# Low-rank gate projection accumulated group by group from the scaled tokens, with the shift term added afterwards

A Trainium2 kernel in Tile, reviewed for correctness before it was run.

## The reference

~~~python
import jax, jax.numpy as jnp
from jax import lax
import numpy as np
D_MODEL = 2048
BATCH = 1
SEQ = 256
DEPTH = 1
GRID_W = 64
CTX_LEN = 256
HEAD_DIM = 128
N_Q_HEADS = 16
N_KV_HEADS = 4
Q_PER_KV = N_Q_HEADS // N_KV_HEADS
WINDOW = 128
BLOCK = 128
ROPE_THETA = 10000.0
GLA_HEADS = 4
GLA_DK = D_MODEL // 2 // GLA_HEADS
GLA_DV = D_MODEL // GLA_HEADS
GLA_LOWRANK = 16
GLA_GATE_NORM = 16.0
GLA_CHUNK = 64
D_FF = 5632
CONV_W = 3
EPS = 1e-6
ATTN_WIDTH = N_Q_HEADS * HEAD_DIM
KV_WIDTH = N_KV_HEADS * HEAD_DIM
GLA_K_WIDTH = GLA_HEADS * GLA_DK
GLA_V_WIDTH = GLA_HEADS * GLA_DV
IN_SPLITS = (ATTN_WIDTH, KV_WIDTH, KV_WIDTH, GLA_K_WIDTH, GLA_K_WIDTH, GLA_V_WIDTH, GLA_V_WIDTH,
             GLA_LOWRANK, GLA_LOWRANK, D_MODEL, D_MODEL)
IN_WIDTH = sum(IN_SPLITS)
kernel_name = "hybrid_swa_gla_convffn_prefix_dit"
def rms_norm(x, g):
    xf = x.astype(jnp.float32)
    y = xf * lax.rsqrt(jnp.mean(xf * xf, axis=-1, keepdims=True) + EPS)
    return (y * g.astype(jnp.float32)).astype(x.dtype)
def modulate(x, g, shift, scale):
    return rms_norm(x, g) * (1 + scale) + shift
def split_heads(a, n_heads):
    return a.reshape(*a.shape[:-1], n_heads, -1)
def axial_rope_angles(n):
    rows = n // GRID_W
    row = jnp.repeat(jnp.arange(rows), GRID_W)
    col = jnp.tile(jnp.arange(GRID_W), rows)
    n_freq = HEAD_DIM // 4
    inv = ROPE_THETA ** (-jnp.arange(n_freq, dtype=jnp.float32) / n_freq)
    ang = jnp.concatenate([row[:, None] * inv, col[:, None] * inv], axis=-1)
    return jnp.cos(ang), jnp.sin(ang)
def apply_rope(x, cos, sin):
    half = HEAD_DIM // 2
    x1, x2 = x[..., :half].astype(jnp.float32), x[..., half:].astype(jnp.float32)
    c, s = cos[None, :, None, :], sin[None, :, None, :]
    return jnp.concatenate([x1 * c - x2 * s, x2 * c + x1 * s], axis=-1).astype(x.dtype)
def gqa_scores(q5, k):
    return jnp.einsum("bqhgd,bkhd->bhgqk", q5, k).astype(jnp.float32) * (HEAD_DIM ** -0.5)
def attend_with_sink(parts, sink_g):
    sink_b = sink_g[None, :, :, None]
    m = sink_b
    for s, _ in parts:
        m = jnp.maximum(m, s.max(axis=-1))
    denom = jnp.exp(sink_b - m)
    out = None
    for s, val in parts:
        p = jnp.exp(s - m[..., None])
        denom = denom + p.sum(axis=-1)
        o = jnp.einsum("bhgqk,bkhd->bqhgd", p, val.astype(jnp.float32))
        out = o if out is None else out + o
    return out / jnp.transpose(denom, (0, 3, 1, 2))[..., None]
def windowed_attention(q, k, v, k_ctx, v_ctx, sink):
    B, n = q.shape[:2]
    nb = n // BLOCK
    span = BLOCK + 2 * WINDOW
    pad = ((0, 0), (WINDOW, WINDOW), (0, 0), (0, 0))
    kp, vp = jnp.pad(k, pad), jnp.pad(v, pad)
    qb = jnp.swapaxes(q.reshape(B, nb, BLOCK, N_KV_HEADS, Q_PER_KV, HEAD_DIM), 0, 1)
    sink_g = sink.reshape(N_KV_HEADS, Q_PER_KV).astype(jnp.float32)
    s_ctx_all = None
    def block(args):
        qi, i = args
        start = i * BLOCK
        kw = lax.dynamic_slice_in_dim(kp, start, span, axis=1)
        vw = lax.dynamic_slice_in_dim(vp, start, span, axis=1)
        qpos = start + jnp.arange(BLOCK)
        kpos = start - WINDOW + jnp.arange(span)
        valid = ((jnp.abs(qpos[:, None] - kpos[None, :]) <= WINDOW)
                 & (kpos >= 0)[None, :] & (kpos < n)[None, :])
        s_lat = jnp.where(valid, gqa_scores(qi, kw), -jnp.inf)
        s_ctx = gqa_scores(qi, k_ctx)
        return attend_with_sink([(s_lat, vw), (s_ctx, v_ctx)], sink_g)
    o = lax.map(block, (qb, jnp.arange(nb)))
    return jnp.swapaxes(o, 0, 1).reshape(B, n, ATTN_WIDTH).astype(q.dtype)
def context_attention(q, k, v, sink):
    B, L = q.shape[:2]
    q5 = q.reshape(B, L, N_KV_HEADS, Q_PER_KV, HEAD_DIM)
    sink_g = sink.reshape(N_KV_HEADS, Q_PER_KV).astype(jnp.float32)
    o = attend_with_sink([(gqa_scores(q5, k), v)], sink_g)
    return o.reshape(B, L, ATTN_WIDTH).astype(q.dtype)
def gla_chunked(q, k, v, g, s0):
    B, T, H, _ = q.shape
    dv = v.shape[-1]
    nc = T // GLA_CHUNK
    def to_chunks(a):
        return jnp.transpose(a.reshape(B, nc, GLA_CHUNK, H, a.shape[-1]), (1, 0, 3, 2, 4)).astype(jnp.float32)
    causal = jnp.tril(jnp.ones((GLA_CHUNK, GLA_CHUNK), dtype=bool))[..., None]
    def step(S, inp):
        qc, kc, vc, gc = inp
        b = jnp.cumsum(gc, axis=2)
        b_last = b[:, :, -1:]
        o_inter = jnp.einsum("bhcd,bhde->bhce", qc * jnp.exp(b), S)
        rel = jnp.where(causal, b[:, :, :, None, :] - b[:, :, None, :, :], -jnp.inf)
        A = jnp.einsum("bhtd,bhsd,bhtsd->bhts", qc, kc, jnp.exp(rel))
        o = o_inter + jnp.einsum("bhts,bhse->bhte", A, vc)
        S = (jnp.exp(b_last[:, :, 0])[..., None] * S
             + jnp.einsum("bhsd,bhse->bhde", kc * jnp.exp(b_last - b), vc))
        return S, o
    S, o = lax.scan(step, s0, (to_chunks(q), to_chunks(k), to_chunks(v), to_chunks(g)))
    o = jnp.transpose(o, (1, 0, 3, 2, 4)).reshape(B, T, H, dv)
    return o.astype(v.dtype), S
def gla_final_state(k, v, g):
    b = jnp.cumsum(g.astype(jnp.float32), axis=1)
    w = jnp.exp(b[:, -1:] - b)
    return jnp.einsum("bthd,bthe->bhde", k.astype(jnp.float32) * w, v.astype(jnp.float32))
def flip(a):
    return a[:, ::-1]
def context_gla(q, k, v, gf, gb, need_out):
    if need_out:
        s0 = jnp.zeros((q.shape[0], GLA_HEADS, GLA_DK, GLA_DV), jnp.float32)
        of, sf = gla_chunked(q, k, v, gf, s0)
        ob, sb = gla_chunked(flip(q), flip(k), flip(v), flip(gb), s0)
        return sf, sb, of + flip(ob)
    return gla_final_state(k, v, gf), gla_final_state(flip(k), flip(v), flip(gb)), None
def latent_gla(q, k, v, gf, gb, sf, sb):
    of, _ = gla_chunked(q, k, v, gf, sf)
    ob, _ = gla_chunked(flip(q), flip(k), flip(v), flip(gb), sb)
    return of + flip(ob)
def project_heads(h, w_in, q_norm, k_norm, w_gate_f, b_gate_f, w_gate_b, b_gate_b):
    offs = np.cumsum(IN_SPLITS)[:-1].tolist()
    qa, ka, va, qb, kb, vb, rb, lrf, lrb, gate_a, gate_b = jnp.split(h @ w_in, offs, axis=-1)
    qa = rms_norm(split_heads(qa, N_Q_HEADS), q_norm)
    ka = rms_norm(split_heads(ka, N_KV_HEADS), k_norm)
    va = split_heads(va, N_KV_HEADS)
    qb = split_heads(qb, GLA_HEADS) * (GLA_DK ** -0.5)
    kb = split_heads(kb, GLA_HEADS)
    vb = split_heads(vb, GLA_HEADS)
    gf = split_heads(jax.nn.log_sigmoid((lrf @ w_gate_f + b_gate_f).astype(jnp.float32)) / GLA_GATE_NORM, GLA_HEADS)
    gb = split_heads(jax.nn.log_sigmoid((lrb @ w_gate_b + b_gate_b).astype(jnp.float32)) / GLA_GATE_NORM, GLA_HEADS)
    return qa, ka, va, qb, kb, vb, rb, gf, gb, gate_a, gate_b
def merge_branches(o_attn, o_gla, rb, gate_a, gate_b, gla_norm, w_attn_o, w_gla_o, w_out):
    B, T = o_attn.shape[:2]
    y_att = o_attn @ w_attn_o
    y_gla = (rms_norm(o_gla, gla_norm).reshape(B, T, GLA_V_WIDTH) * jax.nn.silu(rb)) @ w_gla_o
    return (jax.nn.sigmoid(gate_a) * y_att + jax.nn.sigmoid(gate_b) * y_gla) @ w_out
def conv_ffn(h, w_up, conv_w, conv_b, w_down):
    T = h.shape[1]
    u = h @ w_up
    up = jnp.pad(u, ((0, 0), (CONV_W // 2, CONV_W // 2), (0, 0)))
    u = sum(up[:, j:j + T] * conv_w[j] for j in range(CONV_W)) + conv_b
    a, g = jnp.split(u, 2, axis=-1)
    return (jax.nn.silu(a) * g) @ w_down
def setup_inputs(seed: int = 0) -> dict:
    key = jax.random.key(seed)
    ks = jax.random.split(key, 24)
    D, L = D_MODEL, DEPTH
    def nrm(k, shape, s):
        return jax.random.normal(k, shape, jnp.float32) * s
    return {
        "x": nrm(ks[0], (BATCH, SEQ, D), 1.0),
        "c": nrm(ks[1], (BATCH, D), 1.0),
        "ctx": nrm(ks[2], (BATCH, CTX_LEN, D), 1.0),
        "c_ctx": nrm(ks[3], (D,), 1.0),
        "w_mod": nrm(ks[4], (L, D, 6 * D), 0.5 * D ** -0.5),
        "b_mod": nrm(ks[5], (L, 6 * D), 0.02),
        "g_mix": 1.0 + nrm(ks[6], (L, D), 0.05),
        "w_in": nrm(ks[7], (L, D, IN_WIDTH), D ** -0.5),
        "q_norm": 1.0 + nrm(ks[8], (L, HEAD_DIM), 0.05),
        "k_norm": 1.0 + nrm(ks[9], (L, HEAD_DIM), 0.05),
        "attn_sink": nrm(ks[10], (L, N_Q_HEADS), 0.5),
        "w_gate_f": nrm(ks[11], (L, GLA_LOWRANK, GLA_K_WIDTH), GLA_LOWRANK ** -0.5),
        "b_gate_f": nrm(ks[12], (L, GLA_K_WIDTH), 0.1),
        "w_gate_b": nrm(ks[13], (L, GLA_LOWRANK, GLA_K_WIDTH), GLA_LOWRANK ** -0.5),
        "b_gate_b": nrm(ks[14], (L, GLA_K_WIDTH), 0.1),
        "gla_norm": 1.0 + nrm(ks[15], (L, GLA_DV), 0.05),
        "w_attn_o": nrm(ks[16], (L, ATTN_WIDTH, D), ATTN_WIDTH ** -0.5),
        "w_gla_o": nrm(ks[17], (L, GLA_V_WIDTH, D), GLA_V_WIDTH ** -0.5),
        "w_out": nrm(ks[18], (L, D, D), D ** -0.5),
        "g_ffn": 1.0 + nrm(ks[19], (L, D), 0.05),
        "w_up": nrm(ks[20], (L, D, 2 * D_FF), D ** -0.5),
        "conv_w": nrm(ks[21], (L, CONV_W, 2 * D_FF), CONV_W ** -0.5),
        "conv_b": nrm(ks[22], (L, 2 * D_FF), 0.02),
        "w_down": nrm(ks[23], (L, D_FF, D), D_FF ** -0.5),
    }
def reference(x, c, ctx, c_ctx, w_mod, b_mod, g_mix, w_in, q_norm, k_norm, attn_sink,
              w_gate_f, b_gate_f, w_gate_b, b_gate_b, gla_norm, w_attn_o, w_gla_o, w_out,
              g_ffn, w_up, conv_w, conv_b, w_down):
    n = x.shape[1]
    cos, sin = axial_rope_angles(n)
    for l in range(DEPTH):
        last = l == DEPTH - 1
        mod_x = jnp.split((jax.nn.silu(c) @ w_mod[l] + b_mod[l])[:, None, :], 6, axis=-1)
        mod_c = jnp.split((jax.nn.silu(c_ctx) @ w_mod[l] + b_mod[l])[None, None, :], 6, axis=-1)
        proj = lambda h: project_heads(h, w_in[l], q_norm[l], k_norm[l],
                                       w_gate_f[l], b_gate_f[l], w_gate_b[l], b_gate_b[l])
        qa, ka, va, qb, kb, vb, rb, gf, gb, gate_a, gate_b = proj(modulate(x, g_mix[l], mod_x[0], mod_x[1]))
        qa, ka = apply_rope(qa, cos, sin), apply_rope(ka, cos, sin)
        cqa, cka, cva, cqb, ckb, cvb, crb, cgf, cgb, cgate_a, cgate_b = proj(
            modulate(ctx, g_mix[l], mod_c[0], mod_c[1]))
        o_attn = windowed_attention(qa, ka, va, cka, cva, attn_sink[l])
        sf, sb, o_gla_c = context_gla(cqb, ckb, cvb, cgf, cgb, need_out=not last)
        o_gla = latent_gla(qb, kb, vb, gf, gb, sf, sb)
        x = x + mod_x[2] * merge_branches(o_attn, o_gla, rb, gate_a, gate_b, gla_norm[l],
                                          w_attn_o[l], w_gla_o[l], w_out[l])
        x = x + mod_x[5] * conv_ffn(modulate(x, g_ffn[l], mod_x[3], mod_x[4]),
                                    w_up[l], conv_w[l], conv_b[l], w_down[l])
        if not last:
            o_attn_c = context_attention(cqa, cka, cva, attn_sink[l])
            ctx = ctx + mod_c[2] * merge_branches(o_attn_c, o_gla_c, crb, cgate_a, cgate_b, gla_norm[l],
                                                  w_attn_o[l], w_gla_o[l], w_out[l])
            ctx = ctx + mod_c[5] * conv_ffn(modulate(ctx, g_ffn[l], mod_c[3], mod_c[4]),
                                            w_up[l], conv_w[l], conv_b[l], w_down[l])
    return x
_drawn_inputs = setup_inputs
def setup_inputs(seed=0):
    import zlib
    import numpy as np
    out = dict(_drawn_inputs(seed))
    spreads = {}
    factors = {'b_mod': 2.771,
     'g_mix': 4.929,
     'q_norm': 8.0,
     'k_norm': 8.0,
     'attn_sink': 8.0,
     'w_gate_f': 3.885,
     'b_gate_f': 8.0,
     'w_gate_b': 4.315,
     'b_gate_b': 8.0,
     'gla_norm': 8.0,
     'g_ffn': 3.663,
     'conv_b': 8.0}
    for name, (base, spread) in spreads.items():
        noise = np.random.default_rng([zlib.crc32(name.encode()), seed]).standard_normal(out[name].shape)
        drawn = base * np.exp(spread * noise) if base else spread * noise
        out[name] = __import__('jax').numpy.asarray(drawn.astype(out[name].dtype))
    for name, factor in factors.items():
        out[name] = (out[name] * factor).astype(out[name].dtype)
    return out
~~~

## The kernel before

This version passed the check below.

Parts that the change does not touch are left out, as marked.

~~~python
from contextlib import ExitStack
import numpy as np
import concourse.bass as bass
import concourse.tile as tile
from concourse import mybir
F32 = mybir.dt.float32
F32R = mybir.dt.float32r
U8 = mybir.dt.uint8
AF = mybir.ActivationFunctionType
ALU = mybir.AluOpType
AX = mybir.AxisListType
PSUM = bass.MemoryType.PSUM
P = 128
D = 2048
T = 256
KT = D // P
HD = 128
GRID_W = 64
EPS = 1e-6
NEG = -3.0e38
QA, KA, VA, QB, KB, VB, RB = 0, 2048, 2560, 3072, 4096, 5120, 7168
LR, GA, GB = 9216, 9248, 11296
DFF = 5632
SCALE = HD ** -0.5
def layer_kernel(ctx, tc, A, out):
    nc = tc.nc
    V, S, G, PE = nc.vector, nc.scalar, nc.gpsimd, nc.tensor
    pool = lambda *a, **k: ctx.enter_context(tc.tile_pool(*a, **k))
# ... lines 29 to 40 left out
    def M(name, shape, dt=F32):
        return big.tile(shape, dt, name=name, tag="M")
    def W2(tag, name, shape, dt=F32):
        return f2.tile(shape, dt, name=name, tag=tag, bufs=F2_BUFS[tag])
    def bank(name, shape=(P, 512), side=False):
        return ps.tile(list(shape), F32, name=name, tag="side" if side else "main", bufs=3 if side else 1)
# ... lines 47 to 49 left out
    def in_order(*ins):
        for a, b in zip(ins, ins[1:]):
            tc.add_manual_dep(b, a.name, mybir.DependencyInfo(
                mybir.DependencyClass.NoSync, mybir.DependencyReason.DATA), reason="order")
    last, pin = [None], [None]
    opening = []
    def pe_seq(i):
        if opening and opening[0] is not i.ins:
            in_order(opening[0], i.ins)
# ... lines 59 to 64 left out
    def after(i):
        if pin[0] is not None:
            tc.add_manual_dep(i.ins, pin[0].name, mybir.DependencyInfo(
# ... lines 68 to 74 left out
    def load(dst, src):
# ... lines 76 to 78 left out
        elif chain:
            tc.add_manual_dep(d, chain[-1].name, mybir.DependencyInfo(
# ... lines 81 to 83 left out
    ident = cst.tile([P, P], F32, name="ident")
# ... lines 85 to 87 left out
    crow = sm.tile([32, P], F32, name="crow", tag="t128", bufs=2)
    nc.scalar.dma_start(crow[0:16, :], A["c"][0].rearrange("(k p) -> k p", p=P))
    nc.scalar.dma_start(crow[16:32, :], A["c_ctx"].rearrange("(k p) -> k p", p=P))
    sel = cst.tile([P, 34], F32, name="sel")
    G.dma_start(sel, A["k_sel"])
    ones = cst.tile([P, P], F32, name="ones")
# ... lines 94 to 99 left out
    csd = dram.tile([KT, P], F32, name="csd")
# ... lines 101 to 105 left out
    def columns(name, parts, eng=G, put=None):
        rows = sm.tile([P, P], F32, name="rows", tag="t128", bufs=2)
# ... lines 108 to 112 left out
        t = cst.tile([P, n], F32, name=name)
# ... lines 114 to 159 left out
    def wload(src):
        n = src.shape[0] // P
        raw = wr.tile([P, 2, 512], F32, name="raw", tag="raw")
# ... lines 163 to 170 left out
    def wsplit_raw(raw, n=2):
        with tc.high_priority():
            hi = wh.tile([P, 2, 512], F32R, name="whi", tag="whi")
            lo = wh.tile([P, 2, 512], F32R, name="wlo", tag="wlo")
# ... lines 175 to 184 left out
    def proj_nat(w, r0, c0, kts, lhs, evac, by_tile=False, mid=None):
        banks = [acc.tile([P, 512], F32, name="acc", tag="acc") for _ in lhs]
# ... lines 187 to 217 left out
    def proj_T(w, c0, kts, rhs, evac, mid=None):
        n = len(rhs)
        per = 2 // n
        banks = [acc.tile([P, 512], F32, name="acc", tag="acc") for _ in range(4 // per)]
        for k0 in kts[::2]:
# ... lines 223 to 225 left out
            for part in range(2):
                if part:
                    (mid or midway)()
                for f in range(4):
                    for k in range(nk):
                        kt = k0 + k
                        w_ = (lo if part else hi)[:, k, f * P:(f + 1) * P]
                        for i, r in enumerate(rhs):
# ... lines 234 to 238 left out
                            if part == 0:
                                mm(o, w_, alo, start=False, stop=False, skip_group_check=True)
        for i in range(len(banks)):
            evac(i, banks[i])
    def proj_pair(w, c0, kts, pair, banks, evac):
        for k0 in kts[::2]:
            tick()
            nk = min(2, kts[-1] + 1 - k0)
            hi, lo = wsplit(w[k0 * P:(k0 + nk) * P, c0:c0 + 512])
            for f in range(4):
                for k in range(nk):
                    mm(banks[f], hi[:, k, f * P:(f + 1) * P], pair(k0 + k),
                                  start=(k0 + k == kts[0]), stop=False, skip_group_check=True)
            for f in range(4):
                for k in range(nk):
                    mm(banks[f][:, 0:T], lo[:, k, f * P:(f + 1) * P], pair(k0 + k)[:, 0, :],
                              start=False, stop=(k0 + k == kts[-1]), skip_group_check=True)
        for f in range(4):
            evac(f, banks[f])
    ALL = list(range(KT))
    def mod_both(part, t0, n, dst, put=None):
        a = []
        c0, w = part * D + t0 * P, n * P
        nk = 16 // n
        def step(k0):
            if k0 == 0:
                a.append(bank(f"pm{part}_{t0}", (P, w), side=True))
            raw = M("mraw", [P, nk, w])
            load(raw, w_mod[k0 * P:(k0 + nk) * P, c0:c0 + w].rearrange("(c p) d -> p c d", p=P))
            for k in range(nk):
                kt = k0 + k
                q = 32 * (kt % 4)
                mm_b(a[0][q:q + 32, :], cS[:, kt, :], raw[:, k, :], start=(kt < 4), stop=(kt >= 12))
            if k0 == KT - nk:
                tr = W2("fb", "mtr", [P, n, 4, 32])
                V.transpose(tr.rearrange("p a b c -> p (a b c)"), a[0])
                a.append(tr)
                if put is not None:
                    put(end)
        def end():
            pc = bank(f"pcol{part}_{t0}", (32, n * 4, 2))
            mm_b(pc, sel[:, 0:32], a[1].rearrange("p a b c -> p (a b) c")[:, :, 0:2], start=True, stop=True)
            pv = pc.rearrange("p (a b) c -> p b c a", b=4)
            for b4 in range(4):
                V.tensor_copy(dst[32 * b4:32 * b4 + 32, :, t0:t0 + n], pv[:, b4, :, :])
            b0 = part * 16 + t0
            d = dst[:, :, t0:t0 + n]
            V.tensor_tensor(d, d, bmod[:, b0:b0 + n].unsqueeze(1).to_broadcast([P, 2, n]), op=ALU.add)
        steps = [lambda k0=k0: step(k0) for k0 in range(0, KT, nk)]
        return steps if put is not None else steps + [end]
    def mod_latent(parts, begin=None):
        seq = [(part, dst, h, j) for h in range(2) for part, dst in parts for j in range(KT)]
        raws, row = {}, []
        def get(i):
            if 0 <= i < len(seq) and i not in raws:
                part, _, h, j = seq[i]
                raws[i] = wr.tile([P, 2, 512], F32, name="raw", tag="raw").rearrange("p a b -> p (a b)")
                load(raws[i], A["w_modT"][part - 2, h, j])
        def half(h):
            row[:] = [f2.tile([P, 1024], F32, name="csrow", tag="mod", bufs=1)]
            load(row[0], csd[8 * h:8 * h + 8, :].rearrange("k p -> (k p)").partition_broadcast(P))
        def step(i):
            part, dst, h, j = seq[i]
            get(i)
            get(i + 1)
            d = dst[:, j:j + 1]
            b0 = part * 16 + j
            i0 = V.tensor_tensor_reduce(out=raws[i], in0=raws[i], in1=row[0], scale=1.0,
                                        scalar=d if h else bmod[:, b0:b0 + 1],
                                        op0=ALU.mult, op1=ALU.add, accum_out=d).ins
            if begin is not None and i == 0:
                in_order(begin, i0)
            in_order(last_lo[0], i0)
# ... lines 312 to 315 left out
    def rows_from_cols(name, col):
        pt = bank("pt_" + name, (KT, P), side=True)
        turn_b(pt, col, ident)
        row = sm.tile([KT, P], F32, name="row", tag="t128", bufs=2)
        S.activation(row, pt, AF.Copy)
        d = dram.tile([KT, P], F32, name="d" + name)
        G.dma_start(d, row)
# ... lines 323 to 325 left out
    shift1 = cst.tile([P, 2, KT], F32, name="shift1")
    scale1 = cst.tile([P, 2, KT], F32, name="scale1")
    shift2 = cst.tile([P, KT], F32, name="shift2")
    scale2 = cst.tile([P, KT], F32, name="scale2")
    gcol1 = cst.tile([P, KT], F32, name="gcol1")
    gcol2 = cst.tile([P, KT], F32, name="gcol2")
    def rms_scale(ss, n, shape):
        v = sm.tile(shape, F32, name="msq", tag="msq")
        r = sm.tile(shape, F32, name="rstd", tag="rstd")
        t = sm.tile(shape, F32, name="newt", tag="newt")
# ... lines 336 to 343 left out
    groups = [(0, 2), (2, 2), (4, 4), (8, 4), (12, 4)]
    mods = [[mod_both(part, t0, n, dst, put) for part, dst in ((1, scale1), (0, shift1))]
            for (t0, n), put in zip(groups, [None, None] + 3 * [lambda fn: defer(0, fn)])]
    xr = [M(f"xr{i}", [P, 8, T]) for i in range(4)]
    rrow1 = []
    kbt = M("kb0", [P, 4, 512])
    vb0 = M("vb0", [P, 4, 512])
    def load_tokens(s):
        x = []
        for t in range(2):
            x_ = x00
            if s or t:
                x_ = M(f"x{s}{t}", [P, D])
                load(x_, A["ctx" if s else "x"][0][t * P:(t + 1) * P, :])
            x.append(x_)
        return x
    def square(eng, x_, t, ss):
        junk = (kbt, vb0)[t].rearrange("p a b -> p (a b)")
        if eng is S:
            return S.activation(junk, x_, AF.Square, accum_out=ss[:, t:t + 1]).ins
        return V.scalar_tensor_tensor(junk, x_, 1.0, x_, op0=ALU.mult, op1=ALU.mult,
                                      accum_out=ss[:, t:t + 1]).ins
    def turn_tokens(s, t, x_):
        for g in range(4):
            pt = bank("ptx", (P, 4, P), side=True)
            for k in range(4):
                kt = g * 4 + k
                i = PE.transpose(pt[:, k, :], x_[:, kt * P:(kt + 1) * P], ident)
                if not s + t + kt:
                    opening[:] = [i.ins]
                pe_seq(i)
            dst = xr[2 * s + g // 2][:, (g % 2) * 4:(g % 2) * 4 + 4, t * P:(t + 1) * P]
            if g % 2:
                i = V.tensor_copy(dst, pt).ins
            else:
                S.activation(dst, pt, AF.Copy)
        return i
    def factors(ss):
        cols = rms_scale(ss, D, [P, 2])
        dgs = [sm.tile([P, P], F32, name="dg", tag="t128", bufs=2) for _ in range(2)]
# ... lines 384 to 386 left out
    def factor_row(s, dgs):
        pr = bank("pr", (P, T), side=True)
        for t in range(2):
            pe_seq(PE.matmul(pr[:, t * P:(t + 1) * P], ones[:, 0:P], dgs[t], start=True, stop=True))
        r = W2("fa", f"rrow{s}", [P, T])
        S.activation(r, pr, AF.Copy)
        rrow1.append(r)
    def h_tok(s, t):
        return lambda kt: (hh[s][kt // 8][:, kt % 8, t * P:(t + 1) * P],
                           hl[s][kt // 8][:, kt % 8, t * P:(t + 1) * P])
    def h_all(s):
        return lambda kt: (hh[s][kt // 8][:, kt % 8, :], hl[s][kt // 8][:, kt % 8, :])
    h_x = [h_tok(0, 0), h_tok(0, 1)]
    h_xc = h_x + [h_tok(1, 0), h_tok(1, 1)]
    def affine_split(hi, lo, xk, row, scale, shift):
        a = V.scalar_tensor_tensor(xk, xk, scale, row, op0=ALU.mult, op1=ALU.mult)
        S.activation(hi, xk, AF.Identity, bias=shift)
        b = V.scalar_tensor_tensor(lo, xk, shift, hi.bitcast(F32), op0=ALU.add, op1=ALU.subtract)
        return a.ins, b.ins
    def affine_scale(s, t0, n):
        sc = scale1[:, s, t0:t0 + n]
        V.scalar_tensor_tensor(sc, sc, 1.0, gmix[:, t0:t0 + n], op0=ALU.add, op1=ALU.mult)
        for kt in range(t0, t0 + n):
            xk = xr[2 * s + kt // 8][:, kt % 8, :]
            V.scalar_tensor_tensor(xk, xk, scale1[:, s, kt:kt + 1], rrow1[s], op0=ALU.mult, op1=ALU.mult)
    def affine_shift(s, t0, n):
        for kt in range(t0, t0 + n):
            xk = xr[2 * s + kt // 8][:, kt % 8, :]
            sh = shift1[:, s, kt:kt + 1]
            hi, lo = hh[s][kt // 8][:, kt % 8, :], hl[s][kt // 8][:, kt % 8, :]
            j = S.activation(hi, xk, AF.Identity, bias=sh).ins
            i = V.scalar_tensor_tensor(lo, xk, sh, hi.bitcast(F32), op0=ALU.add, op1=ALU.subtract).ins
        return i, j
    def add_to(dst, first):
        def evac(i, b):
            if first:
                S.activation(dst(i), b, AF.Copy)
            else:
                V.tensor_tensor(dst(i), dst(i), b, op=ALU.add)
        return evac
    hh, hl = [[], []], [[], []]
    def more_h(half):
        for s in range(2):
            hh[s].append(M(f"h{s}{half}hi", [P, 8, T], F32R))
            hl[s].append(M(f"h{s}{half}lo", [P, 8, T], F32R))
    warm = acc.tile([P, 512], F32, name="warm", tag="acc")
    def idle(n):
        for _ in range(n):
            pe_seq(PE.transpose(warm[:, 0:P], ident, ident))
    x_t = load_tokens(0)
    sums = [sm.tile([P, 2], F32, name="ss0", tag="ss0", bufs=2) for _ in range(2)]
    square(S, x_t[0], 0, sums[0])
    i = turn_tokens(0, 0, x_t[0])
    in_order(i, square(V, x_t[1], 1, sums[0]))
    turn_tokens(0, 1, x_t[1])
    turn_c1[0]()
    (a0, a1, ea), (b0, b1, eb) = mods[0]
    a0()
    dgs = factors(sums[0])
    a1()
    factor_row(0, dgs)
    idle(8)
    ea()
    b0()
    affine_scale(0, *groups[0])
    idle(12)
    b1()
    idle(6)
    eb()
    idle(14)
    more_h(0)
    qb0 = [W2("fc", "qb0", [P, 512]) for _ in range(4)]
    kts = ALL[0:2]
    early.extend(wload(w_in[0:2 * P, QB + j * 512:QB + j * 512 + 512]) for j in range(2))
    x_t = load_tokens(1)
    raws = [wload(w_in[0:2 * P, c:c + 512]) for c in (KB, VB)]
    i, j = affine_shift(0, *groups[0])
    hold.append(i)
    hold_hi.extend([None, j])
    proj_T(w_in, QB, kts, [h_all(0)], add_to(lambda i: qb0[i], True))
    sq0 = square(S, x_t[0], 0, sums[1])
    sq1 = square(V, x_t[1], 1, sums[1])
    proj_T(w_in, QB + 512, kts, [h_all(0)], add_to(lambda i: qb0[2 + i], True))
    in_order(last_lo[0], sq1)
    hold_hi.append(sq0)
    hold.append(sq1)
    early.append(wsplit_raw(raws[0]))
    dgs = factors(sums[1])
    for t in range(2):
        turn_tokens(1, t, x_t[t])
    early.append(wsplit_raw(raws[1]))
    (a0, a1, ea), (b0, b1, eb) = mods[1]
    a0()
    factor_row(1, dgs)
    a1()
    affine_scale(1, *groups[0])
    affine_shift(1, *groups[0])
    def mid_k():
        ea()
        b0()
        for s in range(2):
            affine_scale(s, *groups[1])
    def mid_v():
        eb()
        hi.append(affine_shift(0, *groups[1])[1])
    def evac_v(i, b):
        if i < 2:
            V.tensor_copy(vb0[:, i, :], b)
        else:
            in_order(hi[0], S.activation(vb0[:, i, :], b, AF.Copy).ins)
    hi = []
    proj_T(w_in, KB, kts, [h_all(0), h_all(1)], add_to(lambda i: kbt[:, i, :], True), mid=mid_k)
    b1()
    early.extend(wload(w_in[2 * P:4 * P, c:c + 512]) for c in (QB, QB + 512, KB, VB))
    proj_nat(w_in, 0, VB, kts, h_xc, evac_v, mid=mid_v)
    affine_shift(1, *groups[1])
    for gi, (t0, n) in enumerate(groups):
        if gi == 0:
            continue
        kts = ALL[t0:t0 + n]
        flush()
        while bg_steps:
            bg_steps.pop(0)()
        flush()
        if gi + 1 < len(groups):
            bg_steps.extend(mods[gi + 1][0] + mods[gi + 1][1])
            ticks = 4 * ((n + 1) // 2)
            bg_rate[:] = [(1.4 if gi > 1 else 1.0) * len(bg_steps) / ticks + 0.01, 0.0]
        if t0 == 8:
            more_h(1)
        for s in range(2):
            if gi > 1:
                affine_scale(s, t0, n)
                affine_shift(s, t0, n)
            if s == 0:
                for j in range(2):
                    proj_T(w_in, QB + j * 512, kts, [h_all(0)], add_to(lambda i, j=j: qb0[2 * j + i], False))
        proj_T(w_in, KB, kts, [h_all(0), h_all(1)], add_to(lambda i: kbt[:, i, :], False))
        proj_nat(w_in, 0, VB, kts, h_xc, add_to(lambda i: vb0[:, i, :], False), mid=flush if gi == 1 else None)
        opening.clear()
    chain.clear()
    cw0 = columns("cw0", [A["conv_w"][0, 0], A["b_gate_f"][0], A["b_gate_b"][0]])
    nbg = cw0[:, 88:104]
    V.tensor_scalar(nbg, nbg, -1.0, None, op0=ALU.mult)
    lmask = cst.tile([P, 7, P], U8, name="lmask")
    lm = M("lm", [P, 7, P])
    G.dma_start(lm, A["k_lmask"])
    V.tensor_copy(lmask, lm)
    wtm = M("wtm", [P, 1024])
    for j in range(4):
        G.dma_start(wtm[32 * j:32 * j + 16, :], A["w_gate_f"][0])
        G.dma_start(wtm[32 * j + 16:32 * j + 32, :], A["w_gate_b"][0])
    wgl = M("wgl", [P, 2048], F32R)
    wg = wgl[:, 0:1024]
    lr = wgl[:, 1024:2048].rearrange("p (d t) -> p d t", d=2)
    S.activation(wg, wtm, AF.Copy)
    V.tensor_tensor(wg[64:P, :], wtm[64:P, :], wg[64:P, :].bitcast(F32), op=ALU.subtract)
    wlr = W2("fb", "wlr", [P, KT, 32])
    G.dma_start(wlr, w_in[:, LR:LR + 32].rearrange("(k p) d -> p k d", p=P))
    pl = bank("plr")
    for k4 in range(4):
        for s in range(2):
            for part in (hh, hl):
                for k in range(4):
                    kt = 4 * k4 + k
                    PE.matmul(pl[32 * k:32 * k + 32, s * T:(s + 1) * T], wlr[:, kt, :],
                              part[s][kt // 8][:, kt % 8, :].bitcast(F32),
                              start=(k4 == 0 and s == 0 and part is hh),
                              stop=(k4 == 3 and part is hl), skip_group_check=True)
    lrp = W2("fb", "lrp", [P, 512])
    S.activation(lrp, pl, AF.Copy)
    pl = bank("plr2")
    for j in range(4):
        PE.matmul(pl[32 * j:32 * j + 32, :], sel[:, 0:32], lrp, start=True, stop=True)
    for d in range(2):
        mk = sel[:, 32 + d:33 + d]
        S.activation(lr[:, d, :], pl, AF.Identity, scale=mk)
        for q in (32, 96):
            r = lr[q:q + 32, d, :]
            V.scalar_tensor_tensor(r, pl[q:q + 32, :], mk[q:q + 32, :], r.bitcast(F32),
                                   op0=ALU.mult, op1=ALU.subtract)
    ssg = sm.tile([P, 4, 2], F32, name="ssg", bufs=1)
    og = []
    def q_evac(half):
        def eq(i, b):
            S.activation(qbt[:, half * 4 + 2 * i:half * 4 + 2 * i + 2, :],
                         b.rearrange("p (f t) -> p f t", f=2), AF.Copy, scale=1.0 / 16)
        return eq
    def gla_A(h, kb, qb, res):
        k_ = kb[:, (h % 2) * 2:(h % 2) * 2 + 2, 0:T]
        kc = kb[:, (h % 2) * 2:(h % 2) * 2 + 2, T:2 * T]
        q_ = qb[:, 2 * h:2 * h + 2, :]
        R = M("segs", [P, 4, 2, T])
        PF, SB, SX, PX = (R[:, i] for i in range(4))
        G.memset(R[:, 2:4], 0.0)
        gc = []
        for d in range(2):
            g_ = W2("fc", "gc", [P, 2, T])
            for dt in range(2):
                f = 2 * h + dt
                pz = bank("pz", side=True)
                mm_b(pz, wg[:, f * P:(f + 1) * P], lr[:, d, :], start=True, stop=True)
                b = nbg[:, d * 8 + f:d * 8 + f + 1]
                e = W2("fb", "ge", [P, 512])
                S.activation(e, pz, AF.Abs, scale=-1.0, bias=b)
                mn = W2("fb", "gm", [P, 512])
                S.activation(mn, pz, AF.Relu, scale=-1.0, bias=b)
                S.activation(e, e, AF.Exp, scale=-1.0)
                S.activation(e, e, AF.Ln, bias=ones[:, 0:1])
                V.tensor_tensor((PF if d == 0 else SB)[:, dt, :], mn[:, 0:T], e[:, 0:T], op=ALU.add)
                G.tensor_tensor(g_[:, dt, :], mn[:, T:2 * T], e[:, T:2 * T], op=ALU.add)
            gc.append(g_)
            yield
        at = sm.tile([P, 2, P], F32, name="at", tag="at", bufs=1)
        pa = bank("pa", (P, 2, P), side=True)
        for t in range(2):
            for dt in range(2):
# ... lines 604 to 609 left out
        def products(lv, q2, k2):
            pa = bank("pa", (P, 2, P), side=True)
            for t in range(2):
                tq = t if lv < 7 else 1 - t
# ... lines 614 to 658 left out
        tot = sm.tile([P, 2], F32, name="tot", tag="tot", bufs=2)
# ... lines 660 to 666 left out
        for dt in range(2):
            S.activation(kf[:, dt, :], kf[:, dt, :], AF.Exp, scale=1.0 / 16, bias=tot[:, dt:dt + 1])
        S.activation(kg, kg, AF.Exp, scale=-1.0 / 16)
        V.tensor_tensor(kf, kf, kc, op=ALU.mult)
        V.tensor_tensor(kg, kg, kc, op=ALU.mult)
        yield
        yield
        pa = bank("pa", (P, 2, T), side=True)
        for t in range(2):
            for i, (kk, qq) in enumerate(((kf, q2), (kg, q3))):
                for dt in range(2):
                    mm_b(pa[:, t, :], kk[:, dt, t * P:(t + 1) * P], qq[:, dt, :],
                              start=(i == 0 and dt == 0), stop=(i == 1 and dt == 1))
        atc = [W2("fc", "atc", [P, 2, T], F32R) for _ in range(2)]
        split(atc[0], atc[1], pa)
        res.extend((ats, atc))
    def gla_o(h, a, vh, vl):
# ... lines 684 to 686 left out
        for t in range(2):
            po = bank("po", side=True)
            n = 0
            for s in range(4):
# ... lines 691 to 696 left out
                for x_, y_ in ((ah, vh), (ah, vl), (al, vh)):
                    mm_b(po, x_, y_[:, s, :], start=(n == 0), stop=(n == 11))
                    n += 1
            S.activation(og[h // 2][:, h % 2, t, :], po, AF.Copy)
            junk = W2("fb", "junk", [P, 512])
            S.activation(junk, po, AF.Square, accum_out=ssg[:, h, t:t + 1])
    def v_block(c0, name):
        vh, vl = M(name + "h", [P, 4, 512], F32R), M(name + "l", [P, 4, 512], F32R)
        proj_nat(w_in, 0, c0, ALL, h_xc, lambda i, b: split(vh[:, i, :], vl[:, i, :], b))
        return vh, vl
    bg_steps.extend(mod_latent(((3, shift2), (4, scale2), (2, gcol1))))
# ... lines 708 to 719 left out
    def kb_block():
        kb = M("kb1", [P, 4, 512])
        proj_T(w_in, KB + 512, ALL, [h_all(0), h_all(1)], lambda i, b: S.activation(kb[:, i, :], b, AF.Copy))
        return kb
    a, kb1 = with_gla(0, kbt, kb_block)
# ... lines 725 to 739 left out
    G.dma_start(rope, A["k_rope"])
    norms = W2("fb", "norms", [P, 2, P])
    G.dma_start(norms[:, 0, :], A["q_norm"][0].partition_broadcast(P))
    G.dma_start(norms[:, 1, :], A["k_norm"][0].partition_broadcast(P))
    sink = cst.tile([P, 16], F32, name="sink")
# ... lines 745 to 751 left out
    def norm_rope(b, r, t, tag):
        y = W2(tag, "y", [P, 4, P])
        S.activation(y, b.rearrange("p (h d) -> p h d", h=4), AF.Copy)
        sq = W2("fc", "sq", [P, 512])
        S.activation(sq, y.rearrange("p h d -> p (h d)"), AF.Square)
        s4 = sm.tile([P, 4], F32, name="s4", tag="s4")
# ... lines 758 to 760 left out
        z = sq.rearrange("p (h d) -> p h d", h=4)
        if r is None:
            V.tensor_tensor(z, y, norms[:, 1:2, :].to_broadcast([P, 4, P]), op=ALU.mult)
            return z
# ... lines 765 to 771 left out
    def ka_evac(i, b):
        z = norm_rope(b, rk if i < 2 else None, i % 2, "fa")
        def turn():
            pt = bank("ptk", (P, 4, P))
            for h in range(4):
                turn_b(pt[:, h, :], z[:, h, :], ident)
# ... lines 778 to 795 left out
    def attend(g, qT):
# ... lines 797 to 799 left out
        for t in range(2):
            mx = sm.tile([P, 4], F32, name="mx", tag="mx")
            es = sm.tile([P, 4], F32, name="es", tag="es")
            ds_ = sm.tile([P, 4], F32, name="ds", tag="ds")
# ... lines 804 to 863 left out
    def to_T(src, hi, lo, j, t):
        pt = bank("pto", (P, 4, P), side=True)
        for k in range(4):
            turn_b(pt[:, k, :], src[:, k * P:(k + 1) * P], ident)
        q4 = slice((j % 2) * 4, (j % 2) * 4 + 4)
        split(hi[j // 2][:, q4, t * P:(t + 1) * P], lo[j // 2][:, q4, t * P:(t + 1) * P], pt)
    for j in range(4):
        def rb_evac(t, b, j=j):
# ... lines 872 to 876 left out
            defer(4 + t, lambda: to_T(s_, gh, gl, j, t))
        proj_nat(w_in, 0, RB + j * 512, ALL, h_x, rb_evac)
    def tok(hi, lo, t):
        return lambda kt: (hi[kt // 8][:, kt % 8, t * P:(t + 1) * P],
# ... lines 881 to 888 left out
    for j in range(4):
        if j:
            m1.append([W2("fc", "m1", [P, 512]) for _ in range(2)])
            proj_nat(w_in, 0, GA + j * 512, ALL, h_x, lambda t, b: S.activation(m1[-1][t], b, AF.Sigmoid))
        a1 = m1[-1]
        a2 = [W2("fc", "m2", [P, 512]) for _ in range(2)]
        def at_evac(t, b, a1=a1, j=j):
            if j == 0:
                S.activation(a1[t], a1[t], AF.Sigmoid)
            V.tensor_tensor(a1[t], b, a1[t], op=ALU.mult)
        proj_nat(A["w_attn_o"][0], 0, j * 512, ALL, [tok(oh, ol, 0), tok(oh, ol, 1)], at_evac)
        proj_nat(w_in, 0, GB + j * 512, ALL, h_x,
                 lambda t, b, a2=a2: sig.append(S.activation(a2[t], b, AF.Sigmoid)))
        def mg_evac(t, b, j=j, a1=a1, a2=a2):
            V.tensor_tensor(a2[t], b, a2[t], op=ALU.mult)
            V.tensor_tensor(a2[t], a2[t], a1[t], op=ALU.add)
            defer(3 + t, lambda: to_T(a2[t], mh, ml, j, t))
        proj_nat(A["w_gla_o"][0], 0, j * 512, ALL, [tok(gh, gl, 0), tok(gh, gl, 1)], mg_evac)
    with tc.issue_after(sig[-1].ins):
        S.preload_act_table_set("natural_log_exp_and_others")
# ... lines 909 to 917 left out
    ub = sm.tile([P, 4], F32, name="ub", bufs=1)
    def shifted(f, h):
        raw = wr.tile([P, 2, 512], F32, name="raw", tag="raw").rearrange("p a b -> p (a b)")
        load(raw, A["w_upT"][f, h])
        i = V.tensor_tensor_reduce(out=raw, in0=raw, in1=srow[0][:, h * 1024:h * 1024 + 1024], scale=1.0,
                                   scalar=ub[:, f:f + 1] if h else 0.0,
# ... lines 924 to 928 left out
    ss1 = sm.tile([P, 2, 4], F32, name="ss1", bufs=1)
    added, turned = [], []
    s1 = sm.tile([P, 2], F32, name="s1", bufs=1)
# ... lines 932 to 934 left out
    for j in range(4):
# ... lines 936 to 939 left out
        def wo_evac(t, b, j=j):
# ... lines 941 to 945 left out
            def turn():
                pt = bank("ptx1", (P, 4, P), side=True)
                for k in range(4):
                    turned[:] = [turn_b(pt[:, k, :], x1[t][:, j * 512 + k * P:j * 512 + (k + 1) * P],
                                              ident).ins]
                dst = x1T[j // 2][:, (j % 2) * 4:(j % 2) * 4 + 4, t * P:(t + 1) * P]
                S.activation(dst, pt, AF.Copy)
                if t == 0:
                    return
                for kt in range(4 * j, 4 * j + 4):
                    xk, sc = x1T[kt // 8][:, kt % 8, :], scale2[:, kt:kt + 1]
                    hi, lo = xs[j][:, kt % 4, 0, :], xs[j][:, kt % 4, 1, :]
                    S.activation(hi, xk, AF.Identity, scale=sc)
                    V.scalar_tensor_tensor(lo, xk, sc, hi.bitcast(F32), op0=ALU.mult, op1=ALU.subtract)
            defer((3 if j < 3 else 1) + t, turn)
        proj_nat(A["w_out"][0], 0, j * 512, ALL, [tok(mh, ml, 0), tok(mh, ml, 1)], wo_evac,
                 by_tile=(j == 3))
    fac = sm.tile([P, 2, 4], F32, name="fac", bufs=1)
    rrow = W2("fb", "rrow", [P, T])
    small, dgs = [], []
    for t in range(2):
        v_, r_, q_, c_ = (fac[:, t, i:i + 1] for i in range(4))
        x_ = ss1[:, t, 3:4]
        small.append(V.tensor_scalar(v_, x_, 1.0 / D, s1[:, t:t + 1], op0=ALU.mult, op1=ALU.add).ins)
        S.activation(r_, x_, AF.Ln, scale=1.0 / D, bias=s1[:, t:t + 1])
        S.activation(r_, r_, AF.Exp, scale=-0.5)
        small.append(V.scalar_tensor_tensor(q_, r_, r_, v_, op0=ALU.mult, op1=ALU.mult).ins)
        small.append(V.tensor_scalar(c_, q_, -0.5, 1.5, op0=ALU.mult, op1=ALU.add).ins)
        dg = sm.tile([P, P], F32, name="dg", tag="t128", bufs=2)
# ... lines 975 to 978 left out
    def second_norm():
        pr = bank("pr2", (P, T), side=True)
        for t in range(2):
            mm_b(pr[:, t * P:(t + 1) * P], ones[:, 0:P], dgs[t], start=True, stop=True)
        S.activation(rrow, pr, AF.Copy)
        for kt in range(KT):
            affine_split(h2[kt // 4][:, kt % 4, 0, :], h2[kt // 4][:, kt % 4, 1, :], x1T[kt // 8][:, kt % 8, :],
                         rrow, scale2[:, kt:kt + 1], shift2[:, kt:kt + 1])
# ... lines 987 to 989 left out
    def up_banks(side):
        if side == 0:
            return [acc.tile([P, 512], F32, name="acc", tag="acc") for _ in range(4)]
        return [bank("accs", side=(f > 0)) for f in range(4)]
    cb, = more
    w_up, w_down = A["w_up"][0], A["w_down"][0]
    for half, blocks in enumerate((range(0, 6), range(6, 11))):
# ... lines 997 to 999 left out
        for i, j in enumerate(blocks):
            u = [[W2("fc", "u", [P, 2, T]) for _ in range(2)] for _ in range(2)]
            def up_evac(f, b, side, j=j, u=u, i=i, ah=ah, al=al):
                p_ = f // 2
                uu = u[side][p_]
                d = uu[:, f % 2, :]
                fi = side * 44 + j * 4 + f
                us = W2("fa", "us", [P, T])
                S.activation(us, b[:, T:2 * T], AF.Copy)
                V.tensor_tensor(us, b[:, 0:T], us, op=ALU.add)
                if fi < 4:
                    V.tensor_tensor(us, us, rrow, op=ALU.mult)
                    S.activation(us, us, AF.Identity, bias=ub[:, f:f + 1])
                S.activation(d, us, AF.Identity, scale=cw1[:, fi:fi + 1], bias=cb[:, fi:fi + 1])
                V.scalar_tensor_tensor(d[:, 1:T], us[:, 0:T - 1], cw0[:, fi:fi + 1], d[:, 1:T],
                                       op0=ALU.mult, op1=ALU.add)
                V.scalar_tensor_tensor(d[:, 0:T - 1], us[:, 1:T], cw2[:, fi:fi + 1], d[:, 0:T - 1],
                                       op0=ALU.mult, op1=ALU.add)
                if f % 2 == 0:
                    return
                if side == 0:
                    S.activation(uu, uu, AF.Silu)
                else:
                    V.tensor_tensor(uu, uu, u[0][p_], op=ALU.mult)
                    q = slice((i % 2) * 4 + 2 * p_, (i % 2) * 4 + 2 * p_ + 2)
                    split(ah[i // 2][:, q, :], al[i // 2][:, q, :], uu)
            for side in range(2):
                src = h2 if j or side else xs
                proj_pair(w_up, side * DFF + j * 512, ALL, lambda kt, src=src: src[kt // 4][:, kt % 4, :, :],
                          up_banks(side), lambda f, b, side=side: up_evac(f, b, side))
        if half == 0:
            assert not bg_steps
# ... lines 1032 to 1034 left out
        for j in range(4):
# ... lines 1036 to 1041 left out
                else:
                    if j == 3:
                        in_order(*ends, a_)
                    ends[:] = [V.tensor_tensor(y, x1[t][:, js], y, op=ALU.add).ins]
                    nc.sync.dma_start(out[0, t * P:(t + 1) * P, js], y)
            proj_nat(w_down, blocks[0] * 512, j * 512, list(range(n * 4)), [tok(ah, al, 0), tok(ah, al, 1)],
                     dn_evac, by_tile=(half == 1 and j == 3))
def _consts():
    p = np.arange(P)
    ident = np.eye(P, dtype=np.float32)
    sel = np.zeros((P, 34), np.float32)
    sel[p, p % 32] = 1.0
    sel[:, 32] = p % 32 < 16
    sel[:, 33] = p % 32 >= 16
    lmask = np.zeros((P, 7, P), np.float32)
    for lv in range(7):
        lmask[:, lv, :] = ((p[:, None] >> lv) ^ (p[None, :] >> lv)) == 1
    amask = np.zeros((P, 2, 512), np.float32)
    amask[:, 0, P:2 * P] = np.where(p[None, :] <= p[:, None], 0.0, NEG)
    amask[:, 1, 0:P] = np.where(p[None, :] >= p[:, None], 0.0, NEG)
    t = np.arange(T)
    n_freq = HD // 4
    inv = (np.float32(10000.0) ** (-np.arange(n_freq, dtype=np.float32) / np.float32(n_freq))).astype(np.float32)
    row = (t // GRID_W).astype(np.float32)
    col = (t % GRID_W).astype(np.float32)
    ang = np.concatenate([row[:, None] * inv, col[:, None] * inv], axis=1).astype(np.float32)
    c, s = np.cos(ang), np.sin(ang)
    tab = np.stack([np.concatenate([c, c], 1), np.concatenate([-s, s], 1)], axis=1).astype(np.float32)
    rope = np.ascontiguousarray(tab.reshape(2, P, 2, P).transpose(1, 0, 2, 3))
    return {"k_ident": ident, "k_sel": sel, "k_lmask": lmask,
            "k_amask": amask, "k_rope": rope}
_INS = ["x", "c", "ctx", "c_ctx", "w_mod", "b_mod", "g_mix", "w_in", "q_norm", "k_norm", "attn_sink",
        "w_gate_f", "b_gate_f", "w_gate_b", "b_gate_b", "gla_norm", "w_attn_o", "w_gla_o", "w_out",
        "g_ffn", "w_up", "conv_w", "conv_b", "w_down"]
def kernel(**inputs):
    import concourse.bacc as bacc
    from concourse.bass_utils import run_bass_kernel_spmd
    nc = bacc.Bacc("TRN2", target_bir_lowering=False, num_devices=1,
                   dynamic_dma_scratch_size=4096)
    arrays, aps = {}, {}
    data = {n: np.asarray(inputs[n]) for n in _INS}
    w_mod = np.asarray(data["w_mod"])
    data["w_modT"] = w_mod[0, :, 2 * D:].T.reshape(4, KT, P, 2, 1024).transpose(0, 3, 1, 2, 4)
    data["w_mod"] = w_mod[:, :, :2 * D]
    data["w_upT"] = data["w_up"][0, :, 0:512].T.reshape(4, P, 2, 1024).transpose(0, 2, 1, 3)
    data.update(_consts())
    for name, v in data.items():
        a = np.ascontiguousarray(v)
        arrays[f"in_{name}"] = a
        aps[name] = nc.dram_tensor(f"in_{name}", a.shape, mybir.dt.from_np(a.dtype), kind="ExternalInput").ap()
    out = nc.dram_tensor("out_0", (1, T, D), F32, kind="ExternalOutput").ap()
    with tile.TileContext(nc) as tc:
        with ExitStack() as ctx:
            layer_kernel(ctx, tc, aps, out)
    r = run_bass_kernel_spmd(nc, [arrays], core_ids=[0])
    return r.results[0]["out_0"]
~~~

## The change

The low-rank gate projection used to run as a block of matmuls over the hi and lo halves of the modulated tokens after the first projections. This version spreads it over the token groups. After each group, `low_rank(kts)` multiplies the low-rank weights by the scaled but unshifted tokens in `xr` and accumulates into one PSUM bank, which halves the count of matmuls over the tokens. The missing shift contribution is linear, so it comes from a two-column product with `shift1` and enters as an activation bias. The weights arrive early through a host-packed contiguous array.

~~~diff
--- before.py
+++ after.py
@@ -459,8 +459,18 @@
     kts = ALL[0:2]
     early.extend(wload(w_in[0:2 * P, QB + j * 512:QB + j * 512 + 512]) for j in range(2))
     x_t = load_tokens(1)
     raws = [wload(w_in[0:2 * P, c:c + 512]) for c in (KB, VB)]
+    wlr = W2("fb", "wlr", [P, KT, 32])
+    load(wlr.rearrange("p k d -> p (k d)"), A["k_wlr"])
+    pl = bank("plr")
+    def low_rank(kts):
+        for kt in kts:
+            q = 32 * (kt % 4)
+            for s in range(2):
+                pe_seq(PE.matmul(pl[q:q + 32, s * T:(s + 1) * T], wlr[:, kt, :],
+                                 xr[2 * s + kt // 8][:, kt % 8, :], start=(kt < 4 and s == 0),
+                                 stop=(kt >= 12), skip_group_check=True))
     i, j = affine_shift(0, *groups[0])
     hold.append(i)
     hold_hi.extend([None, j])
     proj_T(w_in, QB, kts, [h_all(0)], add_to(lambda i: qb0[i], True))
@@ -499,8 +509,9 @@
     b1()
     early.extend(wload(w_in[2 * P:4 * P, c:c + 512]) for c in (QB, QB + 512, KB, VB))
     proj_nat(w_in, 0, VB, kts, h_xc, evac_v, mid=mid_v)
     affine_shift(1, *groups[1])
+    low_rank(kts)
     for gi, (t0, n) in enumerate(groups):
         if gi == 0:
             continue
         kts = ALL[t0:t0 + n]
@@ -522,8 +533,9 @@
                 for j in range(2):
                     proj_T(w_in, QB + j * 512, kts, [h_all(0)], add_to(lambda i, j=j: qb0[2 * j + i], False))
         proj_T(w_in, KB, kts, [h_all(0), h_all(1)], add_to(lambda i: kbt[:, i, :], False))
         proj_nat(w_in, 0, VB, kts, h_xc, add_to(lambda i: vb0[:, i, :], False), mid=flush if gi == 1 else None)
+        low_rank(kts)
         opening.clear()
     chain.clear()
     cw0 = columns("cw0", [A["conv_w"][0, 0], A["b_gate_f"][0], A["b_gate_b"][0]])
     nbg = cw0[:, 88:104]
@@ -540,22 +552,17 @@
     wg = wgl[:, 0:1024]
     lr = wgl[:, 1024:2048].rearrange("p (d t) -> p d t", d=2)
     S.activation(wg, wtm, AF.Copy)
     V.tensor_tensor(wg[64:P, :], wtm[64:P, :], wg[64:P, :].bitcast(F32), op=ALU.subtract)
-    wlr = W2("fb", "wlr", [P, KT, 32])
-    G.dma_start(wlr, w_in[:, LR:LR + 32].rearrange("(k p) d -> p k d", p=P))
-    pl = bank("plr")
-    for k4 in range(4):
-        for s in range(2):
-            for part in (hh, hl):
-                for k in range(4):
-                    kt = 4 * k4 + k
-                    PE.matmul(pl[32 * k:32 * k + 32, s * T:(s + 1) * T], wlr[:, kt, :],
-                              part[s][kt // 8][:, kt % 8, :].bitcast(F32),
-                              start=(k4 == 0 and s == 0 and part is hh),
-                              stop=(k4 == 3 and part is hl), skip_group_check=True)
+    pb = bank("plb", (P, 2), side=True)
+    for kt in ALL:
+        q = 32 * (kt % 4)
+        PE.matmul(pb[q:q + 32, :], wlr[:, kt, :], shift1[:, :, kt], start=(kt < 4), stop=(kt >= 12))
+    pbs = sm.tile([P, 2], F32, name="pbs", bufs=1)
+    S.activation(pbs, pb, AF.Copy)
     lrp = W2("fb", "lrp", [P, 512])
-    S.activation(lrp, pl, AF.Copy)
+    for s in range(2):
+        S.activation(lrp[:, s * T:(s + 1) * T], pl[:, s * T:(s + 1) * T], AF.Identity, bias=pbs[:, s:s + 1])
     pl = bank("plr2")
     for j in range(4):
         PE.matmul(pl[32 * j:32 * j + 32, :], sel[:, 0:32], lrp, start=True, stop=True)
     for d in range(2):
@@ -1083,8 +1090,9 @@
     w_mod = np.asarray(data["w_mod"])
     data["w_modT"] = w_mod[0, :, 2 * D:].T.reshape(4, KT, P, 2, 1024).transpose(0, 3, 1, 2, 4)
     data["w_mod"] = w_mod[:, :, :2 * D]
     data["w_upT"] = data["w_up"][0, :, 0:512].T.reshape(4, P, 2, 1024).transpose(0, 2, 1, 3)
+    data["k_wlr"] = data["w_in"][0, :, LR:LR + 32].reshape(KT, P, 32).transpose(1, 0, 2).reshape(P, KT * 32)
     data.update(_consts())
     for name, v in data.items():
         a = np.ascontiguousarray(v)
         arrays[f"in_{name}"] = a
~~~

## The check

The check is the build for the chip, then a run in the instruction-level simulator with its race detector on. The run must end, and the outputs must be finite and agree with the reference within bounds. The ways it can end:

A. it passes
B. a data race: two accesses to the same memory (SBUF, PSUM or DRAM) that nothing orders, a PSUM bank conflict among them
C. a semaphore race: a wait that different increments can meet, or an increment or clear that is not ordered with a wait and can change what the wait sees
D. deadlock or hang: instructions wait on each other for ever, whether the build finds the cycle, the simulator stops, or the run times out
E. NaN or inf turns up in an output or on the way
F. wrong values: finite, but they differ from the reference by more than the check allows
G. a read of memory that was never written or still holds another tile's data, or an access out of bounds
H. the build refuses the kernel: no space, an operand or instruction that the hardware rules do not allow, or a check of the builder such as low-precision accumulation
I. the chip stops the program with an error

## The review, before the run

**Algebra.** `affine_scale` leaves `xk = x * scale * rrow` in `xr`, and `affine_shift` only reads it, so h = xk + shift. The new `pl` is wlrᵀ·xk. `pb` is wlrᵀ·shift, with the same split of kt over the quadrants (`q = 32 * (kt % 4)`). `sel[:, 0:32]` then sums the four quadrants of `lrp`, so each shift partial counts once. Column s of `shift1[:, :, kt]` matches columns `s * T` of `pl` (0 for x, 1 for ctx), as in `affine_shift`. Nothing rewrites `shift1` after the last group.

**Trips.** `low_rank(kts)` runs before the loop with kts 0–1. In the loop it runs with 2–3, 4–7, 8–11 and 12–15, so every kt appears once. Groups 0 and 1 are scaled for both streams by the direct calls and `mid_k`. Later groups are scaled under `gi > 1`, ahead of the call.

**Written bits of `pl`.** For kt 0–3 the s=0 matmul starts and clears its own bank × quadrant. The s=1 matmul does not start, finds clear bits in columns 256–511 and overwrites. From kt 4 on, everything adds. The Trainium skill's PSUM page gives that zero region as the whole bank times the written quadrants, so kt 2 and 3 starting later in quadrants 64 and 96 do not harm 0 and 32. The old code used the same start pattern. All 128 × 512 words are written before ACT reads them.

**PSUM slots.** `pl` holds the single "main" slot from its first matmul to the two `lrp` activations. In the visible code of that span, `mod_both` uses side banks and the projections use "acc". `plr2` comes after the reads. The body of `columns("cw0", ...)` is hidden. If it took the main slot it would wait for `pl`, but the `lrp` path does not depend on `cw0`, so other ready work can proceed and no cycle forms. `pb` is a side bank with the same four interleaved quadrant groups as `mod_both`.

**The "fb" slots.** `wlr` now holds one slot through all groups. `gla_A` needs `ge` and `gm` together, so there are at least two slots. Beside `wlr` that leaves at least one for the tag's other tiles, `mtr` among them. For group 1, `ea` runs before `b1` writes the next `mtr`. For later groups the deferred `end` comes four steps before the next transpose. `lrp` comes after all of these.

**The "M" slots.** `xr[0]` and `xr[2]` now live to the end of group 2, and `xr[1]` and `xr[3]` to the end of group 4. Group 2 holds 4 xr, kb0, vb0 and 4 h, which is 10 plus `mraw`, the same as group 1 already held. Group 3 holds 2 xr, kb0, vb0 and 8 h, which is 12 plus `mraw`, as before. The second h half is written after `low_rank(4..7)` in code order. That can stall DVE and ACT but cannot close a cycle.

**Ordering.** Tile tracks `xr`, `wlr`, `pl` and `pbs`. `pe_seq` only adds program order on PE. The `wlr` load joins the load chain, and the slot it may need is freed by `ea`, earlier in code. `hold` and `hold_hi` are consumed by weight splits, which `low_rank` does not call.

**Closure.** `low_rank` reads the outer `pl`. It is rebound to `plr2` only after the last call.

**Layouts and dtypes.** The host reshape (KT, P, 32) → (P, KT·32) matches `wlr[:, kt, :]`, and `k_wlr` enters `data` before the arrays are declared. Both matmul operands are F32. The N=2 moving operand is strided by KT elements, which is legal. `pb` and `pbs` are fully written.

**Numerics.** fp32 xk replaces the hi + lo sum. Splitting off the shift changes only rounding.

**Least trust.** The long hold on the single main bank deserves the least trust, because `columns` and other helpers are partly hidden. After it come the two extra words of `pbs` in a tight SBUF. Neither gives a concrete fault.

A 0.90, B 0.01, C 0.01, D 0.03, E 0.005, F 0.015, G 0.01, H 0.015, I 0.005

Forecast: A

## The result

The version deadlocked.

~~~text
DeadlockException: Deadlock detected!
Tile csrow_7484 (needed by I-7485, InstDMACopy from kernel.py::76) is waiting for a slot of tag 'mod' of pool 'f2' (bufs=1); all of that tag's slots are held by csrow_2386.
Tile rows_7537 (needed by I-7538, InstDMACopy from kernel.py::111) is waiting for a slot of tag 't128' of pool 'sm' (bufs=2); all of that tag's slots are held by rows_2058, rows_7534.
Tile pcol1_4_743 (needed by I-744, InstMatmult from kernel.py::71) is waiting for a slot of tag 'main' of pool 'ps' (bufs=1); all of that tag's slots are held by plr_321.
Tile mraw_972 (needed by I-973, InstDMACopy from kernel.py::76) is waiting for a slot of tag 'M' of pool 'big' (bufs=16); all of that tag's slots are held by h00hi_299, h00lo_300, h10hi_301, h10lo_302, kb0_117, mraw_751, mraw_757, mraw_823, mraw_829, mraw_896, mraw_932, vb0_118, xr0_113, xr1_114, xr2_115, xr3_116.
Tile whi_940 (needed by I-942, InstActivation from kernel.py::175) is waiting for a slot of tag 'whi' (without tag= or offset=, a tile's tag is its name) of pool 'wh' (bufs=3); all of that tag's slots are held by whi_763, whi_837, whi_904.
If the tiles on a line above must be live at the same time, raise bufs= for their tag or give some of them another tag.
  line 1101, in kernel: with tile.TileContext(nc) as tc:
~~~

## The repair

A later version passed the same check. Against the failing version:

~~~diff
--- before.py
+++ after.py
@@ -270,19 +270,19 @@
                 q = 32 * (kt % 4)
                 mm_b(a[0][q:q + 32, :], cS[:, kt, :], raw[:, k, :], start=(kt < 4), stop=(kt >= 12))
             if k0 == KT - nk:
                 tr = W2("fb", "mtr", [P, n, 4, 32])
                 V.transpose(tr.rearrange("p a b c -> p (a b c)"), a[0])
                 a.append(tr)
                 if put is not None:
                     put(end)
         def end():
-            pc = bank(f"pcol{part}_{t0}", (32, n * 4, 2))
+            pc = bank(f"pcol{part}_{t0}", (32, n * 4, 2), side=True)
             mm_b(pc, sel[:, 0:32], a[1].rearrange("p a b c -> p (a b) c")[:, :, 0:2], start=True, stop=True)
             pv = pc.rearrange("p (a b) c -> p b c a", b=4)
             for b4 in range(4):
                 V.tensor_copy(dst[32 * b4:32 * b4 + 32, :, t0:t0 + n], pv[:, b4, :, :])
             b0 = part * 16 + t0
             d = dst[:, :, t0:t0 + n]
             V.tensor_tensor(d, d, bmod[:, b0:b0 + n].unsqueeze(1).to_broadcast([P, 2, n]), op=ALU.add)
         steps = [lambda k0=k0: step(k0) for k0 in range(0, KT, nk)]
         return steps if put is not None else steps + [end]
@@ -531,21 +531,20 @@
                 affine_shift(s, t0, n)
             if s == 0:
                 for j in range(2):
                     proj_T(w_in, QB + j * 512, kts, [h_all(0)], add_to(lambda i, j=j: qb0[2 * j + i], False))
         proj_T(w_in, KB, kts, [h_all(0), h_all(1)], add_to(lambda i: kbt[:, i, :], False))
         proj_nat(w_in, 0, VB, kts, h_xc, add_to(lambda i: vb0[:, i, :], False), mid=flush if gi == 1 else None)
         low_rank(kts)
         opening.clear()
     chain.clear()
-    cw0 = columns("cw0", [A["conv_w"][0, 0], A["b_gate_f"][0], A["b_gate_b"][0]])
+    cw0 = columns("cw0", [A["conv_w"][0, 0], A["b_gate_f"][0], A["b_gate_b"][0]], put=turn_c1.append)
     nbg = cw0[:, 88:104]
-    V.tensor_scalar(nbg, nbg, -1.0, None, op0=ALU.mult)
     lmask = cst.tile([P, 7, P], U8, name="lmask")
     lm = M("lm", [P, 7, P])
     G.dma_start(lm, A["k_lmask"])
     V.tensor_copy(lmask, lm)
     wtm = M("wtm", [P, 1024])
     for j in range(4):
         G.dma_start(wtm[32 * j:32 * j + 16, :], A["w_gate_f"][0])
         G.dma_start(wtm[32 * j + 16:32 * j + 32, :], A["w_gate_b"][0])
     wgl = M("wgl", [P, 2048], F32R)
@@ -556,18 +555,20 @@
     pb = bank("plb", (P, 2), side=True)
     for kt in ALL:
         q = 32 * (kt % 4)
         PE.matmul(pb[q:q + 32, :], wlr[:, kt, :], shift1[:, :, kt], start=(kt < 4), stop=(kt >= 12))
     pbs = sm.tile([P, 2], F32, name="pbs", bufs=1)
     S.activation(pbs, pb, AF.Copy)
     lrp = W2("fb", "lrp", [P, 512])
     for s in range(2):
         S.activation(lrp[:, s * T:(s + 1) * T], pl[:, s * T:(s + 1) * T], AF.Identity, bias=pbs[:, s:s + 1])
+    turn_c1[1]()
+    V.tensor_scalar(nbg, nbg, -1.0, None, op0=ALU.mult)
     pl = bank("plr2")
     for j in range(4):
         PE.matmul(pl[32 * j:32 * j + 32, :], sel[:, 0:32], lrp, start=True, stop=True)
     for d in range(2):
         mk = sel[:, 32 + d:33 + d]
         S.activation(lr[:, d, :], pl, AF.Identity, scale=mk)
         for q in (32, 96):
             r = lr[q:q + 32, d, :]
             V.scalar_tensor_tensor(r, pl[q:q + 32, :], mk[q:q + 32, :], r.bitcast(F32),
~~~

## Which parts matter

Each of these was run through the same check:

- only the part of the repair at lines 279 to 279 (from `pc = bank(f"pcol{part}_{t0}", (32, n * 4, 2))`) of the failing version: passed the check
- only the part of the repair at lines 540 to 542 (from `cw0 = columns("cw0", [A["conv_w"][0, 0], A["b_gate_f"][0], A["b_gate_b`) of the failing version: deadlocked, as before
- only the part of the repair at lines 565 to 565 (from `pl = bank("plr2")`) of the failing version: was refused by the build ("IndexError: list index out of range /   line 1105, in kernel: layer_kernel(ctx, tc, aps, out) /   line 565, in layer_kernel: turn_c1[1]()")

## Why

**The fault.** The "main" tag of the PSUM pool has one slot: `bufs=3 if side else 1`. The change makes `plr` hold that slot across the whole group loop. A helper that runs inside the loop still asks for the same slot: `pc = bank(f"pcol{part}_{t0}", (32, n * 4, 2))` in `end()` of `mod_both`, with no `side=True`.

**Code order.**
- The holder comes first. `plr` gets its slot at its first write, the `low_rank(kts)` call before the loop, with kts 0 and 1. Its last readers are the two `lrp` activations after the loop.
- The groups are (0,2), (2,2), (4,4), (8,4), (12,4). The `end` steps of groups 0 and 1 have run by then: `ea`/`eb` in the opening, and `ea` in `mid_k` and `eb` in `mid_v`.
- The waiter comes second. The steps of `mods[2]` (t0 = 4) enter `bg_steps` when `gi` is 1, and part 1 (`scale1`) is first. Its deferred `end` therefore first writes `pcol1_4` after `plr` took the slot and before it is released.

**The cycle.**
1. `pcol1_4` waits for the main slot held by `plr`.
2. `plr` is released only after the `lrp` reads, and these need `low_rank` for kt 4–7, among others.
3. Those matmuls read `xr` after `affine_scale(s, 4, 4)`, which needs `scale1[:, :, 4:8]`.
4. `end()` computes those columns from `pcol1_4`.

So `plr` cannot finish without `pcol1_4`, and `pcol1_4` cannot start until `plr` finishes. The tool reports the slot wait of step 1; the rest follows from the code: `Tile pcol1_4_743 ... is waiting for a slot of tag 'main' of pool 'ps' (bufs=1); all of that tag's slots are held by plr_321.` The `pcol` tiles of the later groups would meet the same wall. There is a second link through `pbs`, which needs every column of `shift1`.

The earlier version wrote `plr` only after the loop, when every `pcol` had come and gone.

**The other lines of the message.** Tag 'M' is full with 4 h, 4 xr, kb0, vb0 and 6 mraw, 16 in all. The lines for `mraw`, `whi`, `rows` and `csrow` concern tiles caught behind the stall. The one-line change below clears the whole message, so none of them is a fault of its own. Their exact chains run partly through lines left out.

**The repair.** `pc = bank(f"pcol{part}_{t0}", (32, n * 4, 2), side=True)` moves `pcol` to the tag with three slots. `scale1` and `shift1` can then be finished while `plr` keeps accumulating. This cures the fault: the edge from `pcol` to `plr` is gone. Run alone, it passed the check.

The change of `cw0` to `put=turn_c1.append`, run alone, deadlocked as before. The part that adds `turn_c1[1]()`, run alone, was refused with an `IndexError`, which fits the missing append. Neither is needed. The two belong together as a postponed turning of `cw0`, and the `nbg` negation moves with it.

**Not settled.** The body of `columns` is left out, so which bank tag it uses is not shown. The evidence does not say why the later version postpones that step. It does show that the original `cw0` lines close no cycle once `pcol` is on "side". Raising the bufs of "main", as the tool suggests in general, was not run, and the bank count of the "acc" pool is left out.

## On a chip

The build stops with the deadlock, so no program reaches a chip. The cycle is not a checker's over-caution, because with a single main slot `plr` needs a value that this program computes through that same slot. This rests on the code and the tool message; nothing was run on a chip.

## The review in hindsight

The review named the right resource, "the long hold on the single main bank", but its paragraph on PSUM slots had already cleared it with a false inventory: "In the visible code of that span, `mod_both` uses side banks and the projections use "acc"." `mod_both` makes two banks. `pm` has `side=True`, but `pcol` in `end()`, printed a few lines below, does not, so it is "main".

The review even placed that function inside the hold, writing "For later groups the deferred `end` comes four steps before the next transpose" while counting "fb" slots. It never asked which PSUM tag `end` takes.

Listing every `bank(` call without `side=True` that runs between the first `low_rank(kts)` and the `lrp` reads, deferred helpers included, would have found it. Following `scale1` from `pcol` to `affine_scale` to `low_rank` then gives the cycle. Doubt went to the hidden `columns` and other partly hidden helpers instead, and D received 0.03.

## What to carry to other kernels

When a change lengthens the life of a tile in a one-slot tag, list every other tile of that tag first written between its new first write and its last read, including those made in deferred helpers. Read the tag at each call; one function may use several. If the long-lived tile's remaining work depends on any tile in that list, the slot wait is a cycle. Moving that tile to another tag removes that wait; the slots of the other tag, and the other tiles in the list, then need the same check.
